# A change to a kernel

A Trainium2 kernel in raw Bass. Each change is traced through the code before it is run; then its result is given, and at the end why.

## The inputs

From the reference program:

~~~python
D_MODEL = 1024
BATCH = 1
SEQ = 512
DEPTH = 2
DEC_BATCH = 8
DEC_SEQ = 1
PAST_LEN = 2048
PAGE_SIZE = 128
EPS = 1e-6
N_SUB = 3
MACARON_W = 0.5
D_FF = 2816
HG_HEADS = 8
HG_KEY = 128
HG_VAL = 128
HG_WIDTH = HG_HEADS * HG_VAL
HG_CHUNK = 64
SSM_HEADS = 16
SSM_HEAD_DIM = 64
SSM_INNER = SSM_HEADS * SSM_HEAD_DIM
SSM_GROUPS = 4
SSM_STATE = 128
SSM_CONV = 4
SSM_CONV_CH = SSM_INNER + 2 * SSM_GROUPS * SSM_STATE
SSM_CHUNK = 64
AB_SIZES = (HG_HEADS * HG_KEY, HG_HEADS * HG_KEY, HG_WIDTH, HG_WIDTH, SSM_INNER, SSM_CONV_CH, SSM_HEADS)
AB_IN = sum(AB_SIZES)
AB_OUT = HG_WIDTH + SSM_INNER
MLA_HEADS = 16
MLA_Q_RANK = 512
MLA_KV_RANK = 256
MLA_NOPE = 128
MLA_ROPE = 64
MLA_V = 128
MLA_SCALE = (MLA_NOPE + MLA_ROPE) ** -0.5
ROPE_THETA = 10000.0
Q_BLOCK = 128
kernel_name = "hgrn2_ssd_mla_macaron_adaln_step"
F32 = jnp.float32
~~~

The reference program's inputs, by name, type and shape:

~~~text
x_prompt: float32 [1, 512, 1024]
x_sample: float32 [8, 1, 1024]
c_prompt: float32 [1, 1024]
c_sample: float32 [8, 1024]
state_hgrn: float32 [8, 8, 128, 128]
state_ssm: float32 [8, 16, 128, 64]
state_conv: float32 [8, 3, 2048]
cache_ckv: float32 [160, 128, 256]
cache_kpe: float32 [160, 128, 64]
page_table: int32 [8, 16]
ada_w: float32 [2, 1024, 9216]
ada_b: float32 [2, 9216]
norm_pre: float32 [2, 3, 1024]
norm_post: float32 [2, 3, 1024]
ffn_wg: float32 [2, 2, 1024, 2816]
ffn_wu: float32 [2, 2, 1024, 2816]
ffn_wd: float32 [2, 2, 2816, 1024]
w_in_ab: float32 [1024, 7184]
w_out_ab: float32 [2048, 1024]
hg_lb_logits: float32 [3, 1024]
hg_norm: float32 [1024]
ssm_conv_w: float32 [4, 2048]
ssm_conv_b: float32 [2048]
ssm_dt_bias: float32 [16]
ssm_a_log: float32 [16]
ssm_d: float32 [16]
ssm_norm: float32 [1024]
mla_w_dq: float32 [1024, 512]
mla_g_q: float32 [512]
mla_w_uq: float32 [512, 3072]
mla_w_dkv: float32 [1024, 320]
mla_g_kv: float32 [256]
mla_w_uk: float32 [256, 16, 128]
mla_w_uv: float32 [256, 16, 128]
mla_w_o: float32 [2048, 1024]
~~~

## The kernel

This version passes the check below. Parts that the changes do not touch are left out, as marked.

~~~python
from contextlib import ExitStack
import numpy as np
import concourse.bass as bass
from concourse import mybir
F32 = mybir.dt.float32
I32 = mybir.dt.int32
ALU = mybir.AluOpType
ACT = mybir.ActivationFunctionType
AX_X = mybir.AxisListType.X
P = 128
D = 1024
DC = D // P
NP_ = 512
NB = 8
T = NP_ + NB
HT = T // 2
FC = 2816 // P
NSEQ = 1 + NB
NMOD = 3 * DC
EPS = 1e-6
CH = 128
NCH = NP_ // CH
LEVELS = (64, 32, 16, 8, 4, 2, 1)
HG = 8
SG_ = 4
GH = 4
HD = 64
MH = 16
RC = 2
ROPE = 64
# ... lines 31 to 36 stand in the diff
_at = 0
# ... lines 38 to 42 left out
def constants():
# ... lines 44 to 59 left out
    half = ROPE // 2
# ... lines 61 to 68 left out
    own = np.full((16, NB, NB), NEG)
# ... lines 70 to 75 left out
    return t, masks
# ... lines 77 to 83 stand in the diff
            if sub != 1:
                LOADS["up", s] = n
# ... lines 86 to 102 left out
def build_program(nc, A, O):
    ctx = ExitStack()
    with ctx:
        def sb(name, shape, dt=F32):
            return ctx.enter_context(nc.sbuf_tensor(name, shape, dt))
        def sem(name):
            return ctx.enter_context(nc.semaphore(name))
        PS = ctx.enter_context(nc.psum_tensor("PS", [P, 8, 512], F32))
        CT = sb("consts", [P, N_CONST])
        MSK = sb("level_masks", [P, len(LEVELS), P], I32)
        X = sb("residual", [P, DC, T])
        H = sb("hidden", [P, DC, T])
        Y = sb("sub_out", [P, DC, T])
        R = sb("inv_rms", [P, T])
        MOD = sb("modulation", [P, NMOD, NSEQ])
        AM = sb("pre_scale", [P, DC, NSEQ])
        GM = sb("post_scale", [P, DC, NSEQ])
# ... lines 120 to 130 stand in the diff
        IDENT, ONES = const("ident"), const("ones")
        class Arena:
            def __init__(self, t, start=0):
                self.t, self.at = t, start
            def take(self, *shape, rows=P):
                n = int(np.prod(shape))
                ap = self.t[0:rows, self.at:self.at + n]
                self.at += n
                assert self.at <= self.t.shape[1], self.at
                if len(shape) == 1:
                    return ap
                names = "abcd"[:len(shape)]
                return ap.rearrange(f"p ({' '.join(names)}) -> p {' '.join(names)}",
                                    **{k: v for k, v in zip(names, shape)})
        ar = Arena(BIG)
        GU = ar.take(FC, T)
        SILU = ar.take(2, T)
        ar = Arena(BIG)
# ... lines 149 to 168 left out
        yar = Arena(Y[:].rearrange("p a b -> p (a b)"))
# ... lines 170 to 172 left out
        ar = Arena(BIG, mix0)
# ... lines 174 to 206 left out
        yar = Arena(Y[:].rearrange("p a b -> p (a b)"))
# ... lines 208 to 211 left out
        ar = Arena(BIG, mix0)
# ... lines 213 to 215 left out
        KPE = ar.take(T)
        QL = ar.take(RC, MH, NB)
        QPS = ar.take(MH, NB, rows=ROPE)
# ... lines 219 to 231 left out
        SNB = ar.take(2, 4)
# ... lines 233 to 254 stand in the diff
        sums_ready = sem("sums_ready")
# ... lines 256 to 259 left out
        gu_ready = sem("gu_ready")
        silu_ready = sem("silu_ready")
        gu_taken = sem("gu_taken")
        y_ready = sem("y_ready")
# ... lines 264 to 270 stand in the diff
        h_exp = sem("h_exp")
# ... lines 272 to 301 left out
        g_proj = sem("g_proj")
# ... lines 303 to 338 left out
        m_proj = sem("m_proj")
# ... lines 340 to 343 left out
        m_norm = sem("m_norm")
# ... lines 345 to 354 left out
        p_k = sem("p_k")
# ... lines 356 to 360 left out
        p_pt = sem("p_pt")
# ... lines 362 to 369 stand in the diff
        b_ex = sem("b_ex")
        b_pn = sem("b_pn")
        b_pt = sem("b_pt")
        b_ptc = sem("b_ptc")
        b_o = sem("b_o")
# ... lines 375 to 377 left out
        def fencer(eng):
            state = [0]
            def fence():
                state[0] += 1
                eng.drain().then_inc(stage_done, 1)
                eng.wait_ge(stage_done, 3 * state[0])
# ... lines 384 to 388 left out
        def apart(eng):
            eng.sem_inc(wait_passed, 1)
        def w_ready(pe, base, i, jj):
            slot = (base + jj) % 2
            pe.wait_ge(w_arrived[slot], i * 16 + 16 * ((base + jj) // 2 + 1))
            return slot
        @block.sync
        def _(sp):
            sp.dma_start(CT[:, :], A["const"]).then_inc(const_in, 16)
            sp.dma_start(MSK[:, :, :], A["masks"]).then_inc(const_in, 16)
            sp.dma_start(X[:, :, :], A["x"]).then_inc(const_in, 16)
            sp.dma_start(CS[:, :, :], A["c"]).then_inc(const_in, 16)
            sp.dma_start(ADB[:, :, :], A["ada_b"]).then_inc(const_in, 16)
            sp.dma_start(NPRE[:, :, :], A["norm_pre"]).then_inc(const_in, 16)
            sp.dma_start(NPOST[:, :, :], A["norm_post"]).then_inc(const_in, 16)
            sp.dma_start(TABLE[:, :], A["page_table"]).then_inc(const_in, 16)
            def load(base, i, jj, tiles, src):
                slot = (base + jj) % 2
                sp.wait_ge(w_free, i * 2 + (base + jj + 1))
                sp.dma_start(W[:, slot, 0:tiles * P], src).then_inc(w_arrived[slot], 16)
# ... lines 409 to 413 left out
            def down(s, src, tiles, first):
                base = LOADS["down", s]
# ... lines 416 to 421 stand in the diff
                if layer == 0:
                    with sp.Fori(0, HG) as h:
# ... lines 424 to 429 left out
                else:
                    base = LOADS["latent"]
                    load(base, 0, 0, 16, A["mla_dq"][0])
                    load(base, 0, 1, 16, A["mla_dq"][1])
                    load(base, 0, 2, 24, A["mla_dkv"])
# ... lines 435 to 448 stand in the diff
                ffn_up(layer * 3 + 2, layer * 2 + 1)
                down(layer * 3 + 2, A["ffn_wd"], FC, (layer * 2 + 1) * DC)
        @block.gpsimd
# ... lines 452 to 465 stand in the diff
            with pool.Fori(0, HG) as h:
                pool.wait_ge(h_done, h + 1)
                apart(pool)
                pool.dma_start(S0, A["state_hgrn"][h]).then_inc(s_loaded, 16)
                pool.wait_ge(h_s, h + 1)
                apart(pool)
                pool.dma_start(O["hgrn_prompt"][h], ST[:, NCH - 1, :]).then_inc(out_stored, 16)
                pool.wait_ge(s_new, h + 1)
                apart(pool)
# ... lines 475 to 481 stand in the diff
                pool.wait_ge(g_done, g + 1)
                apart(pool)
                pool.dma_start(STC, A["state_conv"][g]).then_inc(st_in, 16)
                pool.dma_start(SM0, A["state_ssm"][g]).then_inc(st_in, 16)
# ... lines 486 to 495 left out
                apart(pool)
# ... lines 497 to 513 stand in the diff
        @block.tensor
        def _(pe):
            fence = fencer(pe)
            pe.sem_inc(w_free, 2)
# ... lines 518 to 524 left out
            def tiles(slot, first, n):
# ... lines 526 to 540 stand in the diff
                product(0, [ONES] * DC, rows_of(Y, DC)).then_inc(sums_ready, 1)
# ... lines 542 to 545 left out
            def ffn_up(s, n):
                base = LOADS["up", s]
                with pe.Fori(0, FC // 2) as i:
                    for jj in range(2):
                        slot = w_ready(pe, base, i, jj)
                        pe.wait_ge(gu_taken, i * 2 + (n * FC + jj + 1))
# ... lines 552 to 559 stand in the diff
                with pe.Fori(0, DC // 2) as i:
                    for jj in range(2):
# ... lines 562 to 569 stand in the diff
                with pe.Fori(0, HG) as h:
                    pe.wait_ge(h_done, h + 1)
# ... lines 572 to 579 stand in the diff
                    for c in range(NCH):
                        for k in range(DC):
                            pe.matmul(PS[:, 6, c * P:(c + 1) * P], H[:, k, c * CH:(c + 1) * CH], wi[k],
                                      start=(k == 0), stop=(k == DC - 1))
# ... lines 584 to 591 stand in the diff
                                         const("sel", NB)[:, b * P:(b + 1) * P], VS, start=True, stop=True)
# ... lines 593 to 597 left out
                    for n in range(1 + len(LEVELS)):
# ... lines 599 to 601 left out
                        for c in range(NCH):
                            cc = slice(c * CH, (c + 1) * CH)
# ... lines 604 to 615 left out
                    for c in range(NCH):
                        cc = slice(c * CH, (c + 1) * CH)
# ... lines 618 to 629 left out
            def ssm():
                fence()
                pe.wait_ge(g_in, 80)
                product(0, [DTW[:, k, :] for k in range(DC)], rows_of(H, DC), rows=16).then_inc(d_pe, 1)
# ... lines 634 to 637 left out
                pe.transpose(PS[0:NB, 3, 0:16], DT[:, NP_:T], IDENT[0:16, 0:16]).then_inc(d_pe, 1)
                fence()
                with pe.Fori(0, SG_) as g:
                    pe.wait_ge(g_done, g + 1)
# ... lines 642 to 656 stand in the diff
                        for x in range(2):
# ... lines 658 to 672 left out
                    for c in range(NCH):
                        cc = slice(c * CH, (c + 1) * CH)
# ... lines 675 to 688 left out
                    for j in range(GH):
                        lo = (j % 2) * HD
                        for c in range(NCH):
                            cc = slice(c * CH, (c + 1) * CH)
# ... lines 693 to 707 left out
            def mla():
                base = LOADS["latent"]
                for c in range(4):
# ... lines 711 to 724 stand in the diff
                product(0, [ONES] * 2, rows_of(QN, 2)).then_inc(m_ss, 1)
                product(2, [const("perm")], [QR]).then_inc(m_perm, 1)
# ... lines 727 to 731 left out
                def head_pair(i, jj):
                    n = i * 2 + jj
                    slot = w_ready(pe, LOADS["pairs"], i, jj)
                    pe.wait_ge(p_oc, n * 2 + 2)
                    for c in range(3):
                        product(2 * c, tiles(slot, 4 * ((c + 2) % 3), 4), rows_of(CQ, 4)).then_inc(p_q, 1)
                    pe.wait_ge(p_qc, n * 3 + 3)
                    product(0, [const("perm")], [QR]).then_inc(p_perm, 1)
# ... lines 740 to 753 left out
                    for hh in range(2):
                        for k in range(RC):
# ... lines 756 to 763 stand in the diff
                    pe.wait_ge(p_vc, n + 1)
# ... lines 765 to 772 left out
                    for hh in range(2):
# ... lines 774 to 780 left out
                        for kb in range(4):
# ... lines 782 to 819 stand in the diff
                    for k in range(RC):
                        last = pe.matmul(PS[:, 0, hh * NB:(hh + 1) * NB], W[:, slot, (k * 8 + hh) * P:(k * 8 + hh + 1) * P],
# ... lines 822 to 824 left out
                pe.sem_inc(w_free, 1)
                slot = w_ready(pe, LOADS["uv"], 0, 1)
# ... lines 827 to 832 left out
                pe.sem_inc(w_free, 1)
# ... lines 834 to 841 stand in the diff
                    ssm()
# ... lines 843 to 851 left out
        def _(act):
# ... lines 853 to 856 left out
            def pre_norm(s):
                for c in range(DC):
                    act.activation(Y[:, c, :], X[:, c, :], ACT.Square).then_inc(pre_sq, 1)
                root(2 * s + 1)
                for c in range(DC):
                    act.wait_ge(xr_ready, s * DC + c + 1)
                    act.activation(H[:, c, 0:NP_], H[:, c, 0:NP_], ACT.Identity, bias=MOD[:, c, 0:1],
                                   scale=AM[:, c, 0:1])
# ... lines 865 to 868 left out
            def ffn_up(n):
# ... lines 870 to 881 stand in the diff
            def hgrn():
                act.wait_ge(lb_exp, 1)
                act.activation(LB, LB, ACT.Exp).then_inc(lb_exp, 1)
                fence()
# ... lines 886 to 893 stand in the diff
                    act.activation(BB, FG[:, 0:NP_], ACT.Ln).then_inc(h_lf, 1)
                    act.wait_ge(h_d, h * 9 + 1)
                    act.activation(EB, BB, ACT.Exp).then_inc(h_ex, 1)
                    act.wait_ge(h_d, h * 9 + 2)
                    act.activation(KD, KD, ACT.Exp).then_inc(h_ex, 1)
                    for n in range(len(LEVELS)):
                        act.wait_ge(h_d, h * 9 + (3 + n))
                        act.activation(DL[:, n, :], DL[:, n, :], ACT.Exp).then_inc(h_ex, 1)
                    act.wait_ge(h_kt, h + 1)
                    act.activation(KDT.rearrange("p a b -> p (a b)"), PS[:, 4, :], ACT.Copy).then_inc(h_kdt, 1)
# ... lines 904 to 909 left out
                    act.activation(R[:, :], R[:, :], ACT.Exp, scale=-0.5).then_inc(h_r, 1)
                fence()
            def ssm():
# ... lines 913 to 915 left out
                act.activation(SMS[:, 2:3], SMS[:, 1:2], ACT.Exp).then_inc(d_act, 1)
# ... lines 917 to 923 left out
                with act.Fori(0, SG_) as g:
# ... lines 925 to 936 stand in the diff
                    act.wait_ge(g_xt, g + 1)
                    act.activation(EA.rearrange("p a b -> p (a b)"), PS[:, 7, 256:256 + GH * NB], ACT.Exp)
                    act.wait_ge(g_bc, g + 1)
                    for j in range(GH):
                        act.activation(CEX[:, j, :], PS[:, j, :], ACT.Exp).then_inc(g_bcx, 1)
                    act.wait_ge(g_wl, g + 1)
                    act.activation(WL.rearrange("p a b -> p (a b)"), WL.rearrange("p a b -> p (a b)"), ACT.Exp)
                    act.activation(EL.rearrange("p a b -> p (a b)"), EL.rearrange("p a b -> p (a b)"),
                                   ACT.Exp).then_inc(g_wle, 1)
                    for j in range(GH):
                        act.wait_ge(g_seg, g * 4 + (j + 1))
                        act.activation(SEG[:, j, :], SEG[:, j, :], ACT.Exp).then_inc(g_sege, 1)
# ... lines 949 to 955 left out
                    act.activation(R[:, :], R[:, :], ACT.Exp, scale=-0.5).then_inc(g_r, 1)
                fence()
# ... lines 958 to 963 stand in the diff
                    act.wait_ge(m_proj, 5 + c)
# ... lines 965 to 970 stand in the diff
                    act.activation(R[:, :], R[:, :], ACT.Sqrt).then_inc(m_root, 1)
# ... lines 972 to 974 left out
                with act.Fori(0, MH // 4) as i:
                    for jj in range(2):
                        n = i * 2 + jj
                        for c in range(3):
                            act.wait_ge(p_q, n * 3 + (c + 1))
                            dst = QR if c == 0 else QN[:, c - 1, :]
                            act.activation(two(dst), pair(2 * c), ACT.Copy).then_inc(p_qc, 1)
                        act.wait_ge(p_v, n + 1)
# ... lines 983 to 988 stand in the diff
                                nk = (qb + 1) * P
                                act.wait_ge(p_mx, n * 8 + (hh * 4 + qb + 1))
                                act.activation(PR[:, hh, qb, 0:nk], PS[:, 4 * hh + qb, 0:nk], ACT.Exp,
                                               bias=SNB[:, hh, qb:qb + 1], scale=SCALE,
                                               accum_out=SRS[:, hh, qb:qb + 1]).then_inc(p_pr, 1)
                        for hh in range(2):
# ... lines 995 to 997 left out
                            for kb in range(4):
                                last = act.activation(PTR[:, kb, 0:NP_ - kb * P], PS[:, 4 * hh + kb, 0:NP_ - kb * P],
                                                      ACT.Copy)
                            last.then_inc(p_ptc, 1)
# ... lines 1002 to 1017 stand in the diff
                    act.activation(OC[:, 8 * n:8 * n + 8, NP_:T],
                                   PS[:, n, 0:8 * NB].rearrange("p (a b) -> p a b", a=8), ACT.Copy)
                fence()
# ... lines 1021 to 1028 stand in the diff
                    ssm()
                elif s == 4:
# ... lines 1031 to 1035 left out
        @block.vector
# ... lines 1037 to 1043 stand in the diff
            dve.sem_inc(h_done, 1)
            dve.sem_inc(h_ptk, 4)
            def bcast(ap, axis, n):
                ap = ap.unsqueeze(axis)
                shape = list(ap.shape)
# ... lines 1049 to 1059 stand in the diff
                ts(two(R[:, :]), pair(0), 1.0 / width, EPS, ALU.mult, ALU.add).then_inc(var_ready, 1)
# ... lines 1061 to 1313 left out
            def mla():
# ... lines 1315 to 1334 left out
                with dve.Fori(0, MH // 4) as i:
                    for jj in range(2):
# ... lines 1337 to 1356 left out
                        for hh in range(2):
                            for qb in range(4):
                                nk = (qb + 1) * P
                                dve.wait_ge(p_pr, n * 8 + (hh * 4 + qb + 1))
                                dve.reciprocal(SRI[:, hh, qb:qb + 1], SRS[:, hh, qb:qb + 1])
                                dve.drain()
# ... lines 1363 to 1388 stand in the diff
                fence()
                fence()
            def rotate(dst):
                bank = 2 if dst is KPE else 0
                tt(two(TMP), pair(bank), two(const("sin")), ALU.mult)
                tt(dst, QR, const("cos"), ALU.mult)
                dve.drain()
                return tt(dst, dst, TMP, ALU.add)
            dve.wait_ge(const_in, 128)
# ... lines 1398 to 1405 stand in the diff
                    ssm()
                elif s == 4:
# ... lines 1408 to 1414 stand in the diff
def _lay_out(v):
    cat = np.concatenate
    c = np.ascontiguousarray
    out = {}
    out["const"], out["masks"] = constants()
# ... lines 1420 to 1426 stand in the diff
    g, u = (v[n].reshape(4, DC, P, FC, P).transpose(0, 3, 2, 1, 4).reshape(4 * FC, P, DC * P)
# ... lines 1428 to 1435 left out
    cc = _tiled(w[:, 6656:7168], DC, SG_)
    out["w_hgrn"] = np.stack([cat([q, f], axis=2), cat([i, gate], axis=2)], axis=1).reshape(2 * HG, P, 2 * DC * P)
    out["w_ssm"] = np.stack([cat([xs[0::2], xs[1::2], b], axis=2), cat([cc, z[0::2], z[1::2]], axis=2)],
                            axis=1).reshape(2 * SG_, P, 3 * DC * P)
# ... lines 1440 to 1449 left out
        return cat([xs, bc], axis=2).transpose(1, 3, 2, 0)
# ... lines 1451 to 1468 left out
    out["mla_uv"] = v["mla_w_uv"].reshape(RC, P, 2, 8 * P).transpose(2, 1, 0, 3).reshape(2, P, 16 * P)
    out["mla_wo"] = _tiled(v["mla_w_o"], 16, DC).reshape(DC, P, 16 * P)
# ... lines 1471 to 1479 stand in the diff
_OUTS = {"y": (P, DC, T), "hgrn_prompt": (HG, P, P), "hgrn_sample": (HG, P, NB, P),
         "ssm_prompt": (SG_, P, GH, HD), "ssm_sample": (SG_, P, NB, GH, HD),
         "conv_prompt": (SG_, P, 4, 3), "conv_sample": (SG_, P, 4, 3, NB), "ckv": (P, RC, T), "kpe": (ROPE, T)}
def kernel(**inputs):
# ... lines 1484 to 1488 left out
    A = {n: nc.dram_tensor(f"in_{n}", a.shape, _mybir.dt.from_np(a.dtype), kind="ExternalInput").ap()
# ... lines 1490 to 1495 left out
    ckv = o["ckv"].transpose(2, 1, 0).reshape(T, RC * P)
    kpe = o["kpe"].T
    def rows(a):
# ... lines 1499 to 1508 left out
~~~

## The check

Each version is built for the chip and then run in the instruction-level simulator with its race detector on. The run must end, and the outputs must be finite and agree with the reference within bounds. A version can fail by a data race, a semaphore race, a deadlock, NaN or inf, wrong values, a read of memory that it has not written, or a refusal by the build. The simulator fills memory that was never written with NaN and refuses most reads of bytes that still belong to an earlier tile.

## Change 1, to the kernel above

~~~diff
--- before.py
+++ after.py
@@ -31,6 +31,7 @@
 PAGE = 128
 NPAGE = 16
 PAST = PAGE * NPAGE
+PAGE_W = 4 * PAGE + 64
 SCALE = float((128 + 64) ** -0.5)
 NEG = -1e30
 _COLS = {}
@@ -77,7 +78,8 @@
 WS = 24
 LOADS = {}
 def _plan():
-    n = 0
+    LOADS["mod"] = 0
+    n = NMOD // 3
     for layer in range(2):
         for sub in range(3):
             s = layer * 3 + sub
@@ -120,11 +122,11 @@
         CS = sb("silu_c", [P, DC, NSEQ])
         CE = sb("exp_c", [P, DC, NSEQ])
         W = sb("weight_ring", [P, 2, WS * P])
-        AD = sb("ada_ring", [P, 4, DC * P])
+        AD = sb("ada_chunks", [P, 3 * DC * P])
         ADB = sb("ada_bias", [P, 6, NMOD])
         NPRE = sb("norm_pre", [P, 6, DC])
         NPOST = sb("norm_post", [P, 6, DC])
-        BIG = sb("arena", [P, 22400])
+        BIG = sb("arena", [P, 23600])
         def const(name, rows=P):
             a0, a1 = _COLS[name]
             return CT[0:rows, a0:a1]
@@ -233,22 +235,24 @@
         SRS = ar.take(2, 4)
         SRI = ar.take(2, 4)
         ar = Arena(BIG, mla0)
-        KT = ar.take(RC, PAST)
-        KN_ = ar.take(NPAGE, RC * P)
         QLB = ar.take(RC, MH)
-        QPB = ar.take(MH, rows=ROPE)
+        QPB = ar.take(2, MH)
+        RDG = ar.take(MH, rows=MH)
         PTD = ar.take(NPAGE + 1, MH)
-        DST = ar.take(8, rows=MH)
+        DST = ar.take(12, rows=MH)
+        PD = ar.take(PAST + NB, rows=MH)
         har = Arena(H[:].rearrange("p a b -> p (a b)"))
-        KPT = har.take(PAST, rows=ROPE)
-        PD = har.take(PAST + NB, rows=MH)
+        yar = Arena(Y[:].rearrange("p a b -> p (a b)"))
+        PAGES = [[ar.take(PAGE_W) for _ in range(NPAGE)],
+                 [har.take(PAGE_W) for _ in range(7)] + [yar.take(PAGE_W) for _ in range(7)]
+                 + [ar.take(PAGE_W) for _ in range(2)]]
         TABLE = sb("page_table", [1, NB * NPAGE], I32)
         stage_done = sem("stage_done")
         const_in = sem("const_in")
         wait_passed = sem("wait_passed")
         w_arrived = [sem("w_arrived0"), sem("w_arrived1")]
         w_free = sem("w_free")
-        ada_arrived = [sem(f"ada_arrived{c}") for c in range(4)]
+        ada_arrived = sem("ada_arrived")
         mod_ready = sem("mod_ready")
         mod_taken = sem("mod_taken")
         pre_sq = sem("pre_sq")
@@ -264,7 +268,7 @@
         y_taken = sem("y_taken")
         out_stored = sem("out_stored")
         c_exp = sem("c_exp")
-        N_FENCES = 37
+        N_FENCES = 32
         vec_in = sem("vec_in")
         lb_exp = sem("lb_exp")
         h_proj = sem("h_proj")
@@ -362,8 +366,8 @@
         p_ptc = sem("p_ptc")
         p_o = sem("p_o")
         p_oc = sem("p_oc")
-        k_in = sem("k_in")
-        k_free = sem("k_free")
+        k_in = [sem("k_in0"), sem("k_in1")]
+        k_free = [sem("k_free0"), sem("k_free1")]
         b_q = sem("b_q")
         b_sc = sem("b_sc")
         b_mx = sem("b_mx")
@@ -416,6 +420,12 @@
                 with sp.Fori(0, DC // 2) as i:
                     for jj in range(2):
                         load(base, i, jj, tiles, src[i * 2 + (first + jj)])
+                        if s < 5:
+                            sp.wait_ge(mod_taken, i * 6 + ((s + 1) * NMOD + 3 * jj + 3))
+                            sp.dma_start(AD[:, :], A["ada_w"][i * 2 + ((s + 1) * 8 + jj)]).then_inc(ada_arrived, 16)
+            with sp.Fori(0, NMOD // 6) as i:
+                for jj in range(2):
+                    load(0, i, jj, 24, A["ada_w"][i * 2 + jj])
             for layer in range(2):
                 ffn_up(layer * 3, layer * 2)
                 down(layer * 3, A["ffn_wd"], FC, layer * 2 * DC)
@@ -435,14 +445,13 @@
                     with sp.Fori(0, MH // 4) as i:
                         for jj in range(2):
                             load(LOADS["pairs"], i, jj, 24, A["mla_pairs"][i * 2 + jj])
-                    with sp.Fori(0, NB) as b:
-                        sp.wait_ge(k_free, b + 1)
-                        for pg in range(NPAGE):
-                            page = sp.value_load(TABLE[0:1, bass.ds(b * NPAGE + pg, 1)], min_val=0,
-                                                 max_val=A["ckvT"].shape[0] - 1)
-                            sp.dma_start(KT[:, :, pg * PAGE:(pg + 1) * PAGE], A["ckvT"][page]).then_inc(k_in, 16)
-                            sp.dma_start(KN_[:, pg, :], A["ckv"][page]).then_inc(k_in, 16)
-                            sp.dma_start(KPT[:, pg * PAGE:(pg + 1) * PAGE], A["kpeT"][page]).then_inc(k_in, 16)
+                    with sp.Fori(0, NB // 2) as b:
+                        for bb in range(2):
+                            sp.wait_ge(k_free[bb], b + 1)
+                            for pg in range(NPAGE):
+                                page = sp.value_load(TABLE[0:1, bass.ds(b * (2 * NPAGE) + (bb * NPAGE + pg), 1)],
+                                                     min_val=0, max_val=A["pages"].shape[0] - 1)
+                                sp.dma_start(PAGES[bb][pg], A["pages"][page]).then_inc(k_in[bb], 16)
                     load(LOADS["uv"], 0, 0, 16, A["mla_uv"][0])
                     load(LOADS["uv"], 0, 1, 16, A["mla_uv"][1])
                     down(4, A["mla_wo"], 16, 0)
@@ -452,14 +461,6 @@
         def _(pool):
             pool.sem_inc(s_stored, 1)
             pool.sem_inc(st_ok, 1)
-            def ada(s):
-                with pool.Fori(0, NMOD // 4) as i:
-                    for c in range(4):
-                        pool.wait_ge(mod_taken, i * 4 + (s * NMOD + c + 1))
-                        apart(pool)
-                        pool.dma_start(AD[:, c, :], A["ada_w"][i * 4 + (s * NMOD + c)]).then_inc(ada_arrived[c], 16)
-            ada(0)
-            ada(1)
             pool.wait_ge(stage_done, 3 * 5)
             pool.dma_start(LB, A["lb_logits"]).then_inc(vec_in, 16)
             pool.dma_start(HVEC[:, 2, :], A["hg_norm"]).then_inc(vec_in, 16)
@@ -475,7 +476,7 @@
                 pool.dma_start(O["hgrn_sample"][h], S0).then_inc(out_stored, 16)
                 pool.wait_ge(out_stored, h * 32 + 32)
                 pool.sem_inc(s_stored, 1)
-            pool.wait_ge(stage_done, 3 * 9)
+            pool.wait_ge(stage_done, 3 * 8)
             for dst, name in ((CW, "conv_w"), (DSK, "ssm_d"), (SNW, "ssm_norm"), (DTW, "w_dt"), (SMS[:, 0:2], "ssm_small")):
                 pool.dma_start(dst, A[name]).then_inc(g_in, 16)
             with pool.Fori(0, SG_) as g:
@@ -497,17 +498,13 @@
                 pool.dma_start(O["ssm_sample"][g], SM0).then_inc(st_out, 16)
                 pool.wait_ge(st_out, g * 80 + 80)
                 pool.sem_inc(st_ok, 1)
-            ada(2)
-            ada(3)
-            pool.wait_ge(stage_done, 3 * 24)
+            pool.wait_ge(stage_done, 3 * 21)
             pool.dma_start(GQ, A["mla_gq"]).then_inc(m_cks, 16)
             pool.dma_start(GKV, A["mla_gkv"]).then_inc(m_cks, 16)
-            ada(4)
             pool.wait_ge(m_norm, 3)
             pool.dma_start(O["ckv"], CKV).then_inc(out_stored, 16)
             pool.dma_start(O["kpe"], KPE[0:ROPE, :]).then_inc(out_stored, 16)
             pool.wait_ge(out_stored, 32 * HG + 32)
-            ada(5)
             pool.wait_ge(stage_done, 3 * N_FENCES)
             pool.dma_start(O["y"], X[:, :, :]).then_inc(out_stored, 16)
             pool.wait_ge(out_stored, 32 * HG + 48)
@@ -526,15 +523,18 @@
                 return [W[:, slot, (first + k) * P:(first + k + 1) * P] for k in range(n)]
             def rows_of(buf, n):
                 return [buf[:, k, :] for k in range(n)]
-            def modulation(s):
-                with pe.Fori(0, NMOD // 4) as i:
-                    for c in range(4):
-                        pe.wait_ge(ada_arrived[c], i * 16 + (16 * 6 * s + 16))
-                        pe.wait_ge(mod_taken, i * 4 + (s * NMOD + c + 1))
-                        for k in range(DC):
-                            last = pe.matmul(PS[:, 4 + c, 0:NSEQ], AD[:, c, k * P:(k + 1) * P],
-                                             CS[:, k, :], start=(k == 0), stop=(k == DC - 1))
-                        last.then_inc(mod_ready, 1)
+            def mod_chunks(s, i, jj, tile):
+                for c in range(3):
+                    pe.wait_ge(mod_taken, i * 6 + (s * NMOD + 3 * jj + c + 1))
+                    for k in range(DC):
+                        last = pe.matmul(PS[:, 4 + c, 0:NSEQ], tile(c * DC + k), CS[:, k, :],
+                                         start=(k == 0), stop=(k == DC - 1))
+                    last.then_inc(mod_ready, 1)
+            def modulation():
+                with pe.Fori(0, NMOD // 6) as i:
+                    for jj in range(2):
+                        slot = w_ready(pe, LOADS["mod"], i, jj)
+                        mod_chunks(0, i, jj, lambda t: W[:, slot, t * P:(t + 1) * P])
                 fence()
             def pre_norm(s):
                 pe.wait_ge(pre_sq, DC * (s + 1))
@@ -552,8 +552,6 @@
                         product(4 * jj, tiles(slot, 0, DC), rows_of(H, DC))
                         last = product(4 * jj + 2, tiles(slot, DC, DC), rows_of(H, DC))
                         last.then_inc(gu_ready, 1)
-                        pe.wait_ge(gu_ready, i * 2 + (n * FC + jj + 1))
-                        pe.sem_inc(w_free, 1)
                 fence()
             def down(s, src, nk):
                 base = LOADS["down", s]
@@ -562,8 +560,9 @@
                         slot = w_ready(pe, base, i, jj)
                         pe.wait_ge(y_taken, i * 2 + (s * DC + jj + 1))
                         product(2 * jj, tiles(slot, 0, nk), rows_of(src, nk)).then_inc(y_ready, 1)
-                        pe.wait_ge(y_ready, i * 2 + (s * DC + jj + 1))
-                        pe.sem_inc(w_free, 1)
+                        if s < 5:
+                            pe.wait_ge(ada_arrived, i * 32 + (16 * (8 * s + jj + 1)))
+                            mod_chunks(s + 1, i, jj, lambda t: AD[:, t * P:(t + 1) * P])
                 fence()
             def hgrn():
                 fence()
@@ -572,8 +571,6 @@
                     slot = w_ready(pe, LOADS["hgrn"], h, 0)
                     product(0, tiles(slot, 0, DC), rows_of(H, DC)).then_inc(h_proj, 1)
                     product(2, tiles(slot, DC, DC), rows_of(H, DC)).then_inc(h_proj, 1)
-                    pe.wait_ge(h_proj, h * 4 + 2)
-                    pe.sem_inc(w_free, 1)
                     slot = w_ready(pe, LOADS["hgrn"], h, 1)
                     product(4, tiles(slot, DC, DC), rows_of(H, DC)).then_inc(h_proj, 1)
                     wi = tiles(slot, 0, DC)
@@ -584,8 +581,6 @@
                     for k in range(DC):
                         last = pe.matmul(PS[0:NB, 7, 0:P], H[:, k, NP_:T], wi[k], start=(k == 0), stop=(k == DC - 1))
                     last.then_inc(h_proj, 1)
-                    pe.wait_ge(h_proj, h * 4 + 4)
-                    pe.sem_inc(w_free, 1)
                     pe.wait_ge(h_v, h + 1)
                     for b in range(NB):
                         last = pe.matmul(PS[:, 6 + b // 4, (b % 4) * P:(b % 4 + 1) * P],
@@ -642,15 +637,11 @@
                     slot = w_ready(pe, LOADS["ssm"], g, 0)
                     for c in range(3):
                         product(2 * c, tiles(slot, c * DC, DC), rows_of(H, DC)).then_inc(g_proj, 1)
-                    pe.wait_ge(g_proj, g * 6 + 3)
-                    pe.sem_inc(w_free, 1)
                     slot = w_ready(pe, LOADS["ssm"], g, 1)
                     product(6, tiles(slot, 0, DC), rows_of(H, DC)).then_inc(g_proj, 1)
                     for c in range(2):
                         pe.wait_ge(g_raw, g * 4 + (c + 1))
                         product(2 * c, tiles(slot, (c + 1) * DC, DC), rows_of(H, DC)).then_inc(g_proj, 1)
-                    pe.wait_ge(g_proj, g * 6 + 6)
-                    pe.sem_inc(w_free, 1)
                     pe.wait_ge(g_x, g + 1)
                     pe.wait_ge(g_raw, g * 4 + 4)
                     for c in range(NCH):
@@ -711,14 +702,10 @@
                     if c % 2 == 0:
                         slot = w_ready(pe, base, 0, c // 2)
                     product(2 * c, tiles(slot, (c % 2) * DC, DC), rows_of(H, DC)).then_inc(m_proj, 1)
-                pe.wait_ge(m_proj, 4)
-                pe.sem_inc(w_free, 2)
                 slot = w_ready(pe, base, 0, 2)
                 for c in range(3):
                     pe.wait_ge(m_copy, c + 2)
                     product(2 * (c + 1), tiles(slot, c * DC, DC), rows_of(H, DC)).then_inc(m_proj, 1)
-                pe.wait_ge(m_proj, 7)
-                pe.sem_inc(w_free, 1)
                 product(0, [ONES] * 4, rows_of(Y[:, 4:8, :], 4)).then_inc(m_ss, 1)
                 pe.wait_ge(m_copy, 7)
                 pe.wait_ge(m_var, 1)
@@ -756,8 +743,6 @@
                             last = pe.matmul(PS[:, 4 + hh, :], uk[hh * 2 + k], CKV[:, k, 0:NP_],
                                              start=(k == 0), stop=(k == RC - 1))
                     last.then_inc(p_k, 1)
-                    pe.wait_ge(p_k, n + 1)
-                    pe.sem_inc(w_free, 1)
                     pe.wait_ge(p_kc, n + 1)
                     pe.wait_ge(p_qp, n + 1)
                     pe.wait_ge(p_qlt, n + 1)
@@ -782,38 +767,48 @@
                             last = pe.matmul(PS[:, 4 * hh, kb * P:NP_], VT[:, kb, hh, :], PTR[:, kb, 0:NP_ - kb * P],
                                              start=(kb == 0), stop=(kb == 3))
                         last.then_inc(p_o, 1)
-                with pe.Fori(0, MH // 4) as i:
-                    for jj in range(2):
-                        head_pair(i, jj)
-                fence()
-                pe.sem_inc(k_free, 1)
-                with pe.Fori(0, NB) as b:
+                def decode(b2, bb):
+                    b = b2 * 2 + bb
                     pe.wait_ge(b_q, b + 1)
-                    pe.wait_ge(k_in, b * (48 * NPAGE) + 48 * NPAGE)
+                    pe.wait_ge(k_in[bb], b2 * (16 * NPAGE) + 16 * NPAGE)
                     for kb in range(4):
-                        cc = slice(kb * 512, (kb + 1) * 512)
-                        for r in range(RC):
-                            pe.matmul(PS[0:MH, kb, :], QLB[:, r, :], KT[:, r, cc], start=(r == 0), stop=False)
-                        last = pe.matmul(PS[0:MH, kb, :], QPB, KPT[:, cc], start=False, stop=True)
+                        for pg in range(4 * kb, 4 * kb + 4):
+                            page = PAGES[bb][pg]
+                            out = PS[0:MH, kb, (pg % 4) * PAGE:(pg % 4 + 1) * PAGE]
+                            for r in range(RC):
+                                pe.matmul(out, QLB[:, r, :], page[:, r * PAGE:(r + 1) * PAGE],
+                                          start=(r == 0), stop=False)
+                            for half in range(2):
+                                last = pe.matmul(out[:, half * 64:half * 64 + 64], QPB[:, half, :],
+                                                 page[:, 4 * PAGE:4 * PAGE + 64], start=False, stop=(half == 1))
+                        last.then_inc(b_sc, 1)
                     for r in range(RC):
                         pe.matmul(PS[0:MH, 4, 0:NB], QLB[:, r, :], CKV[:, r, NP_:T], start=(r == 0), stop=False)
-                    pe.matmul(PS[0:MH, 4, 0:NB], QPB, KPE[0:ROPE, NP_:T], start=False, stop=True).then_inc(b_sc, 1)
+                    pe.matmul(PS[0:MH, 4, 0:NB], QPB[0:ROPE, 0, :], KPE[0:ROPE, NP_:T], start=False, stop=True)\
+                        .then_inc(b_sc, 1)
                     pe.wait_ge(b_pn, b + 1)
-                    apart(pe)
                     for pg in range(NPAGE):
-                        pe.transpose(PS[:, 5, pg * MH:(pg + 1) * MH], PD[:, pg * PAGE:(pg + 1) * PAGE],
-                                     IDENT[0:MH, 0:MH])
-                    pe.transpose(PS[0:NB, 6, 0:MH], PD[:, PAST:PAST + NB], IDENT[0:MH, 0:MH]).then_inc(b_pt, 1)
+                        pe.matmul(PS[:, 5, pg * MH:(pg + 1) * MH], PD[:, pg * PAGE:(pg + 1) * PAGE], RDG,
+                                  start=True, stop=True)
+                    pe.matmul(PS[0:NB, 6, 0:MH], PD[:, PAST:PAST + NB], RDG, start=True, stop=True).then_inc(b_pt, 1)
                     pe.wait_ge(b_ptc, b + 1)
                     for r in range(RC):
                         for pg in range(NPAGE):
-                            pe.matmul(PS[:, 7, r * MH:(r + 1) * MH], KN_[:, pg, r * P:(r + 1) * P], PTD[:, pg, :],
+                            pe.matmul(PS[:, 7, r * MH:(r + 1) * MH],
+                                      PAGES[bb][pg][:, (2 + r) * PAGE:(3 + r) * PAGE], PTD[:, pg, :],
                                       start=(pg == 0), stop=False)
                         last = pe.matmul(PS[:, 7, r * MH:(r + 1) * MH], CKVS[:, r, :], PTD[0:NB, NPAGE, :],
                                          start=False, stop=True)
                     last.then_inc(b_o, 1)
-                    pe.wait_ge(b_o, b + 1)
-                    pe.sem_inc(k_free, 1)
+                with pe.Fori(0, MH // 4) as i:
+                    for jj in range(2):
+                        head_pair(i, jj)
+                fence()
+                for bb in range(2):
+                    pe.sem_inc(k_free[bb], 1)
+                with pe.Fori(0, NB // 2) as b2:
+                    for bb in range(2):
+                        decode(b2, bb)
                 fence()
                 slot = w_ready(pe, LOADS["uv"], 0, 0)
                 for hh in range(8):
@@ -834,8 +829,8 @@
                 fence()
             pe.wait_ge(const_in, 128)
             pe.wait_ge(c_exp, 2)
+            modulation()
             for s in range(6):
-                modulation(s)
                 pre_norm(s)
                 if s == 1:
                     hgrn()
@@ -870,12 +865,14 @@
                 with act.Fori(0, FC // 2) as i:
                     for jj in range(2):
                         act.wait_ge(gu_ready, i * 2 + (n * FC + jj + 1))
+                        act.sem_inc(w_free, 1)
                         act.activation(two(SILU[:, jj, :]), pair(4 * jj), ACT.Silu).then_inc(silu_ready, 1)
                 fence()
             def down(s):
                 with act.Fori(0, DC // 2) as i:
                     for jj in range(2):
                         act.wait_ge(y_ready, i * 2 + (s * DC + jj + 1))
+                        act.sem_inc(w_free, 1)
                         act.activation(two(Y[:, i * 2 + jj, :]), pair(2 * jj), ACT.Copy)
                         act.activation(two(H[:, i * 2 + jj, :]), pair(2 * jj), ACT.Square).then_inc(y_taken, 1)
                 fence()
@@ -886,8 +883,11 @@
                 with act.Fori(0, HG) as h:
                     for n, dst in enumerate((E1, E2, E3)):
                         act.wait_ge(h_proj, h * 4 + (n + 1))
+                        if n == 1:
+                            act.sem_inc(w_free, 1)
                         act.activation(two(dst), pair(2 * n), ACT.Exp, scale=-1.0).then_inc(h_exp, 1)
                     act.wait_ge(h_proj, h * 4 + 4)
+                    act.sem_inc(w_free, 1)
                     act.activation(VV.rearrange("p a b -> p (a b)"), PS[:, 6, :], ACT.Copy)
                     act.activation(VS, PS[0:NB, 7, 0:P], ACT.Copy).then_inc(h_v, 1)
                     act.wait_ge(h_f, h + 1)
@@ -925,12 +925,16 @@
                     act.wait_ge(st_ok, g + 1)
                     for c in range(4):
                         act.wait_ge(g_proj, g * 6 + (c + 1))
+                        if c == 2:
+                            act.sem_inc(w_free, 1)
                         act.activation(two(XR[:, c, :]), pair(2 * c), ACT.Copy).then_inc(g_raw, 1)
                     act.wait_ge(g_conv, g + 1)
                     act.activation(EV.rearrange("p a b -> p (a b)"), CV.rearrange("p a b -> p (a b)"), ACT.Exp,
                                    scale=-1.0).then_inc(g_cexp, 1)
                     for z in range(2):
                         act.wait_ge(g_proj, g * 6 + (5 + z))
+                        if z == 1:
+                            act.sem_inc(w_free, 1)
                         act.activation(two(GZ[:, z, :]), pair(2 * z), ACT.Exp, scale=-1.0).then_inc(g_zexp, 1)
                     act.wait_ge(g_tr, g + 1)
                     act.activation(BTK.rearrange("p a b -> p (a b)"), PS[:, 6, :], ACT.Copy).then_inc(g_btk, 1)
@@ -958,6 +962,8 @@
             def mla():
                 for c in range(4):
                     act.wait_ge(m_proj, c + 1)
+                    if c % 2:
+                        act.sem_inc(w_free, 1)
                     act.activation(two(CQ[:, c, :]), pair(2 * c), ACT.Copy)
                     act.activation(two(Y[:, 4 + c, :]), pair(2 * c), ACT.Square).then_inc(m_copy, 1)
                 for c in range(RC):
@@ -965,6 +971,7 @@
                     act.activation(two(CKV[:, c, :]), pair(2 * c + 2), ACT.Copy)
                     act.activation(two(QN[:, c, :]), pair(2 * c + 2), ACT.Square).then_inc(m_copy, 1)
                 act.wait_ge(m_proj, 7)
+                act.sem_inc(w_free, 1)
                 act.activation(two(QR), pair(6), ACT.Copy).then_inc(m_copy, 1)
                 for n in range(2):
                     act.wait_ge(m_var, n + 1)
@@ -983,6 +990,7 @@
                         act.activation(VT.rearrange("p a b c -> p (a b c)").rearrange("p (a b) -> p a b", a=2),
                                        PS[:, 6:8, :], ACT.Copy).then_inc(p_vc, 1)
                         act.wait_ge(p_k, n + 1)
+                        act.sem_inc(w_free, 1)
                         act.activation(KN, PS[:, 4:6, :], ACT.Copy).then_inc(p_kc, 1)
                         for hh in range(2):
                             for qb in range(4):
@@ -1002,16 +1010,21 @@
                             act.wait_ge(p_o, n * 2 + (hh + 1))
                             act.activation(OC[:, n * 2 + hh, 0:NP_], PS[:, 4 * hh, :], ACT.Copy).then_inc(p_oc, 1)
                 fence()
-                with act.Fori(0, NB) as b:
-                    act.wait_ge(b_mx, b + 1)
-                    act.activation(PD[:, 0:PAST].rearrange("p (a b) -> p a b", a=4), PS[0:MH, 0:4, :], ACT.Exp,
-                                   bias=DST[:, 3:4], scale=SCALE, accum_out=DST[:, 4:5])
-                    act.activation(PD[:, PAST:PAST + NB], PS[0:MH, 4, 0:NB], ACT.Exp, bias=DST[:, 3:4], scale=SCALE,
-                                   accum_out=DST[:, 5:6])
-                    act.drain().then_inc(b_ex, 1)
-                    act.wait_ge(b_pt, b + 1)
-                    act.activation(PTD[:, 0:NPAGE, :].rearrange("p a b -> p (a b)"), PS[:, 5, 0:NPAGE * MH], ACT.Copy)
-                    act.activation(PTD[0:NB, NPAGE, :], PS[0:NB, 6, 0:MH], ACT.Copy).then_inc(b_ptc, 1)
+                with act.Fori(0, NB // 2) as b2:
+                    for bb in range(2):
+                        b = b2 * 2 + bb
+                        act.wait_ge(b_mx, b + 1)
+                        act.activation(PD[:, 0:PAST].rearrange("p (a b) -> p a b", a=4), PS[0:MH, 0:4, :], ACT.Exp,
+                                       bias=DST[:, 6:7], scale=SCALE, accum_out=DST[:, 7:8])
+                        act.activation(PD[:, PAST:PAST + NB], PD[:, PAST:PAST + NB], ACT.Exp, bias=DST[:, 6:7],
+                                       scale=SCALE, accum_out=DST[:, 8:9])
+                        act.drain().then_inc(b_ex, 1)
+                        act.wait_ge(b_pt, b + 1)
+                        act.activation(PTD[:, 0:NPAGE, :].rearrange("p a b -> p (a b)"), PS[:, 5, 0:NPAGE * MH],
+                                       ACT.Copy)
+                        act.activation(PTD[0:NB, NPAGE, :], PS[0:NB, 6, 0:MH], ACT.Copy).then_inc(b_ptc, 1)
+                        act.wait_ge(b_o, b + 1)
+                        act.sem_inc(k_free[bb], 1)
                 fence()
                 act.wait_ge(u_o, 2)
                 for n in range(2):
@@ -1021,8 +1034,8 @@
             act.wait_ge(const_in, 128)
             act.activation(CE[:, :, :].rearrange("p a b -> p (a b)"), CS[:, :, :].rearrange("p a b -> p (a b)"),
                            ACT.Exp, scale=-1.0).then_inc(c_exp, 1)
+            fence()
             for s in range(6):
-                fence()
                 pre_norm(s)
                 if s == 1:
                     hgrn()
@@ -1037,7 +1050,7 @@
         def _(dve):
             fence = fencer(dve)
             tt, ts, stt = dve.tensor_tensor, dve.tensor_scalar, dve.scalar_tensor_tensor
-            dve.sem_inc(mod_taken, 4)
+            dve.sem_inc(mod_taken, 3)
             dve.sem_inc(gu_taken, 2)
             dve.sem_inc(y_taken, 2)
             dve.sem_inc(p_oc, 2)
@@ -1049,11 +1062,13 @@
                 shape[axis] = n
                 return ap.to_broadcast(shape)
             def modulation(s):
-                with dve.Fori(0, NMOD // 4) as i:
-                    for c in range(4):
-                        dve.wait_ge(mod_ready, i * 4 + (s * NMOD + c + 1))
-                        ts(MOD[:, i * 4 + c, :], PS[:, 4 + c, 0:NSEQ], ADB[:, s, bass.ds(i * 4 + c, 1)], None,
+                with dve.Fori(0, NMOD // 6) as i:
+                    for c in range(6):
+                        dve.wait_ge(mod_ready, i * 6 + (s * NMOD + c + 1))
+                        ts(MOD[:, i * 6 + c, :], PS[:, 4 + c % 3, 0:NSEQ], ADB[:, s, bass.ds(i * 6 + c, 1)], None,
                            ALU.add).then_inc(mod_taken, 1)
+                        if s == 0 and c % 3 == 2:
+                            dve.sem_inc(w_free, 1)
                 fence()
             def inv_rms(q, width):
                 dve.wait_ge(sums_ready, q)
@@ -1363,26 +1378,30 @@
                                 ts(PR[:, hh, qb, 0:nk], PR[:, hh, qb, 0:nk], SRI[:, hh, qb:qb + 1], None, ALU.mult)\
                                     .then_inc(p_pn, 1)
                 fence()
+                dve.memset(QPB, 0.0)
+                dve.drain()
                 with dve.Fori(0, NB) as b:
                     dve.tensor_copy(QLB, QL[:, :, :, b])
-                    dve.tensor_copy(QPB, QPS[:, :, b])
+                    dve.tensor_copy(QPB[0:ROPE, 0, :], QPS[:, :, b])
+                    dve.tensor_copy(QPB[ROPE:P, 1, :], QPS[:, :, b])
                     dve.drain().then_inc(b_q, 1)
-                    dve.wait_ge(b_sc, b + 1)
-                    tt(PS[0:MH, 4, 0:NB], PS[0:MH, 4, 0:NB], const("own", MH)[:, bass.ds(b * NB, NB)], ALU.add)
-                    dve.tensor_reduce(DST[:, 0:1], PS[0:MH, 0:4, :], mybir.AxisListType.XY, ALU.max)
+                    for kb in range(4):
+                        dve.wait_ge(b_sc, b * 5 + (kb + 1))
+                        dve.reduce_max(DST[:, kb:kb + 1], PS[0:MH, kb, :], AX_X)
+                    dve.wait_ge(b_sc, b * 5 + 5)
+                    tt(PD[:, PAST:PAST + NB], PS[0:MH, 4, 0:NB], const("own", MH)[:, bass.ds(b * NB, NB)], ALU.add)
                     dve.drain()
-                    dve.reduce_max(DST[:, 1:2], PS[0:MH, 4, 0:NB], AX_X)
+                    dve.reduce_max(DST[:, 4:5], PD[:, PAST:PAST + NB], AX_X)
                     dve.drain()
-                    tt(DST[:, 2:3], DST[:, 0:1], DST[:, 1:2], ALU.max)
+                    dve.reduce_max(DST[:, 5:6], DST[:, 0:5], AX_X)
                     dve.drain()
-                    ts(DST[:, 3:4], DST[:, 2:3], -SCALE, None, ALU.mult).then_inc(b_mx, 1)
+                    ts(DST[:, 6:7], DST[:, 5:6], -SCALE, None, ALU.mult).then_inc(b_mx, 1)
                     dve.wait_ge(b_ex, b + 1)
-                    tt(DST[:, 6:7], DST[:, 4:5], DST[:, 5:6], ALU.add)
+                    tt(DST[:, 9:10], DST[:, 7:8], DST[:, 8:9], ALU.add)
                     dve.drain()
-                    dve.reciprocal(DST[:, 7:8], DST[:, 6:7])
+                    dve.reciprocal(DST[:, 10:11], DST[:, 9:10])
                     dve.drain()
-                    ts(PD, PD, DST[:, 7:8], None, ALU.mult)
-                    dve.drain().then_inc(b_pn, 1)
+                    ts(RDG, IDENT[0:MH, 0:MH], DST[:, 10:11], None, ALU.mult).then_inc(b_pn, 1)
                     dve.wait_ge(b_o, b + 1)
                     dve.tensor_copy(OL[:, :, :, b], PS[:, 7, 0:RC * MH].rearrange("p (a b) -> p a b", a=RC))
                     dve.drain().then_inc(b_oc, 1)
@@ -1398,8 +1417,8 @@
             dve.wait_ge(c_exp, 1)
             sigmoid(CE[:, :, :])
             tt(CS[:, :, :], CS[:, :, :], CE[:, :, :], ALU.mult).then_inc(c_exp, 1)
+            modulation(0)
             for s in range(6):
-                modulation(s)
                 pre_norm(s)
                 if s == 1:
                     hgrn()
@@ -1408,7 +1427,10 @@
                     mla()
                 else:
                     ffn_up((0, None, 1, 2, None, 3)[s])
-                fence()
+                if s < 5:
+                    modulation(s + 1)
+                else:
+                    fence()
                 post_norm(s)
 def _tiled(w, k, n):
     return w.reshape(k, P, n, P).transpose(2, 1, 0, 3)
@@ -1420,7 +1442,7 @@
     x = cat([v["x_prompt"][0], v["x_sample"][:, 0]])
     out["x"] = x.T.reshape(DC, P, T).transpose(1, 0, 2)
     out["c"] = cat([v["c_prompt"], v["c_sample"]]).T.reshape(DC, P, NSEQ).transpose(1, 0, 2)
-    out["ada_w"] = v["ada_w"].reshape(2, DC, P, 72, P).transpose(0, 3, 2, 1, 4).reshape(144, P, DC * P)
+    out["ada_w"] = v["ada_w"].reshape(2, DC, P, 24, 3, P).transpose(0, 3, 2, 4, 1, 5).reshape(48, P, 3 * DC * P)
     out["ada_b"] = v["ada_b"].reshape(6, NMOD, P).transpose(2, 0, 1)
     out["norm_pre"] = v["norm_pre"].reshape(6, DC, P).transpose(2, 0, 1)
     out["norm_post"] = v["norm_post"].reshape(6, DC, P).transpose(2, 0, 1)
@@ -1471,9 +1493,9 @@
     out["mla_gq"] = v["mla_g_q"].reshape(4, P).T
     out["mla_gkv"] = v["mla_g_kv"].reshape(RC, P).T
     n_phys = v["cache_ckv"].shape[0]
-    out["ckv"] = v["cache_ckv"]
-    out["ckvT"] = v["cache_ckv"].reshape(n_phys, PAGE, RC, P).transpose(0, 3, 2, 1)
-    out["kpeT"] = v["cache_kpe"].transpose(0, 2, 1)
+    latent_t = v["cache_ckv"].reshape(n_phys, PAGE, RC, P).transpose(0, 3, 2, 1).reshape(n_phys, P, RC * PAGE)
+    rope_t = v["cache_kpe"].reshape(n_phys, 2, 64, ROPE).transpose(0, 1, 3, 2).reshape(n_phys, P, 64)
+    out["pages"] = cat([latent_t, v["cache_ckv"], rope_t], axis=2)
     out["page_table"] = v["page_table"].reshape(1, -1)
     shapes = {"mla_dq": (2, P, 16 * P), "mla_dkv": (P, 24 * P)}
     return {n: c(a).reshape(shapes.get(n, a.shape)) for n, a in out.items()}
~~~

### Trace

1. Hunks in order. PAGE_W = 576. `LOADS["mod"] = 0`, then eight loads precede all others. AD becomes one 3072-float buffer and BIG grows to 23600. Decode buffers: QPB [P,2,16], RDG [16,16], DST 12, PD in BIG, PAGES in BIG, H and Y. `ada_arrived`, `k_in`, `k_free` are reshaped. N_FENCES goes 37 to 32, with pool waits 9→8 and 24→21. SP loads modulation weights through W, then AD inside `down`. PE gets `mod_chunks` in banks 4 to 6. `w_free` increments move from PE to ACT and DVE. Decode is rewritten on PE, ACT and DVE. The host layouts `ada_w` and `pages` are new.

2. Fences. Is every stage count still right? Assume pre_norm and post_norm each hold one fence, since their lines are left out. Old: s=0 has modulation, pre, ffn, down, post = 5; s=1 has modulation 6, pre 7, hgrn 8 and 9. New: modulation(0), pre, ffn, down, post = 5; pre 6, hgrn 7 and 8. The pool's 5 stays and 9 becomes 8. Continuing: ssm 9 to 11, down 12, post 13, s=2 to 17, s=3 to 21, matching `3 * 21`. The old path gives 24 there. Five modulation fences vanish, so 37−5=32. ACT keeps one early `fence()`, PE one in `modulation()`, and DVE has `modulation(s + 1)` or `fence()` where the down fence stood. The counts agree on all three engines.

3. W ring. Load n waits `w_free` ≥ n+1. The start value is 2, so loads 0 to n−2 must be freed. First trip: loads 0 and 1 pass at 2; load 2 needs 3, given by DVE at c=2 after `mod_ready` 3, so PE has finished reading slot 0. Last modulation load 7 needs 8: frees 0 to 5 give 8. Base 8 is even, so slot parity is as before, and `w_arrived` waits 16*(8//2+1)=80 for the first later load in slot 0, after four earlier arrivals. Correct.

4. Is each moved release late enough? ffn: after `gu_ready`, on the last of both products. down: after `y_ready`. hgrn: n==1 waits h_proj 4h+2; the second release follows 4h+4, set on the last wi matmul. ssm: c==2 waits 6g+3, z==1 waits 6g+6. mla: c=1 and c=3 release the two dq loads, m_proj 7 the third; head pairs release after p_k, where PE did before. One release per load remains throughout. TensorE matmuls complete in program order, so each signal covers earlier reads.

5. Could increments from DVE, ACT and PE meet one wait in either order? DVE's releases end before its modulation fence, and ACT's first follows. PE's two uv releases come after the decode fence; ACT's next is after `y_ready` from a later PE matmul. The sequence is causally fixed, so no semaphore race appears.

6. Removed PE self-waits: what did they also order? After h_proj there is `h_v`; after p_k there is `p_kc`; after g_proj, `g_x`; after b_o, the next `b_q`, which DVE issues after its own b_o wait. The removed `apart(pe)` only increments wait_passed, which no printed line waits on.

7. AD. For s=0, i=0, jj=0, SP waits mod_taken 27 = 3+24, all of modulation(0). At jj=1 it waits 30, so three chunks are taken and PE has read AD. Last: s=4, i=3, jj=1 waits 18+120+6=144 = 3+141. PE waits ada_arrived 16, 32, …, 96+16*34=640 for the 40th load; only one DMA is in flight, so no increments mix. PE's chunk q waits q+1, meaning q−2 chunks taken, which frees its bank of three. DVE reads `4 + c % 3`, the same bank. SP's AD d waits only on trip d−1, and PE's trip d needs W d and AD d, so no cycle forms.

8. Banks in `down`: products use 0 to 3, chunks 4 to 6, and ACT reads only 0 to 3. Earlier users of 4 to 7 are behind the ffn, ssm or mla fence.

9. Is MOD overwritten too early? DVE's modulation(s+1) writes MOD before post_norm(s). ACT's read of MOD[:, c, 0:1] lies in pre_norm, behind fences. Whether post_norm reads MOD, or only GM, is in omitted lines; the separate GM buffer is consistent with the latter. This stays open.

10. Layouts. ada_w becomes (2,24,P,3,DC,P): group 2i+jj, tile c*8+k, as `tile(c * DC + k)` reads. Pages: columns 0:256 are transposed latents, 256:512 token rows, 512:576 rope with tokens 64 to 127 on partitions 64:128. QPB half 0 is nonzero only on rows 0:64 and half 1 only on 64:128, after `dve.memset(QPB, 0.0)` and a drain. So the 128-row contraction picks the right tokens, and no unwritten byte enters.

11. Score accumulation. Four pages share a bank on quadrant 0. Each page's `start` clears the bank's bits while earlier pages in it are complete; the Trainium skill's PSUM page says bits, not data, are cleared. The two half matmuls then add onto set bits. Columns 0:64 never get stop, but last_mm has no effect on hardware.

12. Decode order. b_sc gains 4+1 per sample; DVE waits 5b+1 to 5b+5: 1..5, then 36..40 at b=7. Each reduce reads bank kb while PE writes a later one. The PD tail is written by DVE, drained, then read by ACT after b_mx. ACT's `act.drain().then_inc(b_ex, 1)` reaches PE through b_pn, carried by the RDG write. PD.T @ RDG scales each head by its reciprocal: K=16, out [128,16]. The next PD and RDG writes follow b_o. ACT rewrites banks 5 and 6's copy only after b_pt.

13. Page buffers. k_in[bb] needs 256 per trip; k_free[bb] is 1 at start, then ACT adds one after b_o. SP's trip 1 waits 2, so reads of trip 0 are over; b2=3 waits 4. The PE start increments follow a fence of all three engines, so H and Y are no longer projection operands. 7*576=4032 fits 4160. Whether an omitted decode tensor sits in Y cannot be seen.

14. Space. The decode arena after mla0 takes 32+32+16+272+12+2056+18*576=12788, so mla0 may reach 10812. OC 8320 and the visible persistent tensors fit plausibly; mla0 is not printed. Overall growth is 4800−4096=704 bytes, and N_CONST is not printed. A copy from partitions 0:64 to 64:128 is quadrant-aligned with a single tensor input.

15. Weighing: nothing printed fails. The open places are post_norm's use of MOD and the omitted arena lines. The riskiest new access is page DMA into H and Y; the fence before `pe.sem_inc(k_free[bb], 1)` closes it. The forecast is a pass.

Verdict before the run: it passes the check (chance of passing: 74 in 100).

### Result

The version failed with a data race.

~~~text
RaceCondition: Single-core race (core 0)
WRITE(arena) without proper synchronization with prior op READ(arena) that updates out_stored to 272, but this WRITE only waited on out_stored >= 256. The prior op is SDMA packets on SWDGE queue 0 (qPoolDynamic) engines 0,1,2,3,4,5,6,7,8,9,10,11,12,13,14,15 (#61 on engine 0).
Prior Instruction I-1331 :  PL DMACopy wait:S[m_norm]>=3 out=[dt.float32@out_ckv_set:[[1040, 128], [1, 1040]]] in=[dt.float32@arena_set+8326:[[23600, 128], [1, 1040]]] queue=qPoolDynamic mode=Copy oob_is_err=True cce_op=AluOpType.bypass single_packet=False ant_dge_precooked=False  update:S[out_stored]+=16
Current Instruction I-7047 : DVE TensorTensor out=[dt.float32@arena_set:R[DVE_tmp_7052][[23600, 128], [1, 520]]] in=[dt.float32@PS_set+1024:[[4096, 128], [512, 2], [1, 260]], dt.float32@arena_set+11440:[[23600, 128], [1, 520]]] op=AluOpType.mult  update:S[gu_taken]++1
~~~

## Trying a fix

The message pairs Pool's `pool.dma_start(O["ckv"], CKV)`, which reads arena columns 8326 to 9365 and raises `out_stored` to 272, with a DVE write in `ffn_up`. GU spans FC*T = 11440 columns, so it covers CKV; the DVE side is ordered only after 256. Before, Pool waited for 32*HG+32 = 288 and only then issued `ada(5)`; PE needed its `ada_arrived`, and DVE needed PE's `mod_ready`. Deleting `ada(5)` and loading `ada_w` from SP cut that path. Deleting `ada(2)` likewise cut one path from the last `st_out` wait, 80*SG_ = 320, to sublayer 2. A repair must put both store waits before the next arena writes where no other path carries them. DVE just before `modulation(s + 1)` suits: its closing fence carries them to ACT and PE too.

~~~diff
--- before.py
+++ after.py
@@ -1428,4 +1428,8 @@
                 else:
                     ffn_up((0, None, 1, 2, None, 3)[s])
+                if s == 1:
+                    dve.wait_ge(st_out, 80 * SG_)
+                elif s == 4:
+                    dve.wait_ge(out_stored, 32 * HG + 32)
                 if s < 5:
                     modulation(s + 1)
~~~

DVE now reaches the fence of `modulation(5)` only after 288, so both stores have finished reading before GU or SILU is written. Pool's stores need only `m_norm` or earlier group signals, so no cycle forms. Both waits count every increment issued so far; the later store of y comes after Pool's own 288 wait. Fence counts and space are unchanged. What remains is a later fault hidden by this race, such as MOD in post_norm or wrong decode values. Chance of passing: 80 in 100.

The patched version passed the check.

The run confirms that the two added waits let the check pass; the patched version was not run on a chip. The `out_stored` wait cures the race. The cause's "must put both store waits" is not shown for `st_out`: the failing run went through sublayer 2 with no message, and the place of `SM0` is left out. The `st_out` wait is thus perhaps surplus. `modulation(5)` may no longer start before the stores end.

## Why change 1 failed

The Trainium skill's DMA page gives the rule that only the full semaphore count means that all the data of a DMA has landed. It follows that a compute engine that overwrites the source bytes of a store has to be ordered after the store has finished reading them, which that count shows. Before the change, the modulation weights for s=5 were queued behind Pool's wait. Afterwards that wait still ran but gated no DVE work.

On a chip the store would probably end during the long decode, but nothing guarantees it; not run.

The trace in hindsight. Step 2 used the Pool hunk only to recount stages, step 6 listed removed waits for PE alone, and step 1 did not name the removal of `ada` from the Pool queue. No step asked what `pool.wait_ge(out_stored, 32 * HG + 32)` had been holding back through `ada(5)`. Moving the weight loads to SP was treated as moving data and not order.

The printed code shows the loss: after the change that wait is followed only by the final fence wait and the `y` store with its own wait.

Step 15 named the page DMA into `H` and `Y` as the riskiest access, but the reuse of the arena by the last FFN was never visited. Its statement that nothing printed fails was therefore false. The recounted numbers of steps 3, 7 and 14 hold.

To carry over. When loads move off a queue, list every wait that stood before them there, and find what else now keeps later writers off the bytes that those waits protected, above all bytes being stored out by DMA from a reused arena.
